# A change to a kernel

A Trainium2 kernel in Tile. Each change is traced through the code before it is run; then its result is given, and at the end why.

## The inputs

From the reference program:

~~~python
D_MODEL = 2048
BATCH = 1
SEQ = 256
DEPTH = 2
MEM_LEN = 256
N_BRANCH = 4
BRANCH_W = 1024
POOL_GROUPS = 4
POOL_WINDOWS = (2, 4, 8, 16)
POOL_GW = BRANCH_W // POOL_GROUPS
MLA_HEADS = 8
Q_LORA = 512
KV_LORA = 512
QK_NOPE = 128
QK_ROPE = 64
QK_HEAD = QK_NOPE + QK_ROPE
V_HEAD = 128
ROPE_THETA = 10000.0
CONV_W = 3
XATTN_HEADS = 4
XATTN_HEAD_DIM = BRANCH_W // XATTN_HEADS
Q_BLOCK = 128
EPS = 1e-6
IN_SPLITS = (BRANCH_W, BRANCH_W, Q_LORA, KV_LORA, QK_ROPE, BRANCH_W, BRANCH_W, BRANCH_W, BRANCH_W, BRANCH_W, BRANCH_W, BRANCH_W, N_BRANCH * D_MODEL)
N_IN = 9 * BRANCH_W + Q_LORA + KV_LORA + QK_ROPE + N_BRANCH * D_MODEL
kernel_name = 'hybrid_gated_pool_mla_conv_memxattn'
_drawn_inputs = setup_inputs
def setup_inputs(seed: int = 0) -> dict:
    key = jax.random.key(seed)
    ks = jax.random.split(key, 24)
    f32 = jnp.float32
    def nrm(k, shape, scale):
        return jax.random.normal(k, shape, f32) * scale
    def gain(k, shape):
        return 1.0 + 0.02 * jax.random.normal(k, shape, f32)
    offs = jax.random.randint(ks[2], (BATCH, 1), 0, 4096, dtype=jnp.int32)
    positions = offs + jnp.arange(SEQ, dtype=jnp.int32)[None, :]
    return {
        'x': nrm(ks[0], (BATCH, SEQ, D_MODEL), 1.0),
        'mem': nrm(ks[1], (BATCH, MEM_LEN, D_MODEL), 1.0),
        'positions': positions,
        'norm_g': gain(ks[3], (DEPTH, D_MODEL)),
        'w_in': nrm(ks[4], (DEPTH, D_MODEL, N_IN), D_MODEL ** -0.5),
        'gate_b': nrm(ks[5], (DEPTH, N_BRANCH * D_MODEL), 0.02),
        'pool_w': nrm(ks[6], (DEPTH, POOL_GROUPS, POOL_GW, POOL_GW), POOL_GW ** -0.5),
        'pool_scale': gain(ks[7], (DEPTH, BRANCH_W)),
        'q_a_norm_g': gain(ks[8], (DEPTH, Q_LORA)),
        'kv_a_norm_g': gain(ks[9], (DEPTH, KV_LORA)),
        'w_uq': nrm(ks[10], (DEPTH, Q_LORA, MLA_HEADS * QK_HEAD), Q_LORA ** -0.5),
        'w_ukv': nrm(ks[11], (DEPTH, KV_LORA, MLA_HEADS * (QK_NOPE + V_HEAD)), KV_LORA ** -0.5),
        'mla_q_norm_g': gain(ks[12], (DEPTH, QK_HEAD)),
        'mla_k_norm_g': gain(ks[13], (DEPTH, QK_HEAD)),
        'conv_w': nrm(ks[14], (DEPTH, CONV_W, BRANCH_W), CONV_W ** -0.5),
        'mem_norm_g': gain(ks[15], (DEPTH, D_MODEL)),
        'w_mem_kv': nrm(ks[16], (DEPTH, D_MODEL, 2 * BRANCH_W), D_MODEL ** -0.5),
        'xattn_q_norm_g': gain(ks[17], (DEPTH, XATTN_HEAD_DIM)),
        'xattn_k_norm_g': gain(ks[18], (DEPTH, XATTN_HEAD_DIM)),
        'w_branch': nrm(ks[19], (DEPTH, N_BRANCH, BRANCH_W, D_MODEL), BRANCH_W ** -0.5),
        'w_out': nrm(ks[20], (DEPTH, D_MODEL, D_MODEL), D_MODEL ** -0.5),
    }
def setup_inputs(seed=0):
    import zlib
    import numpy as np
    out = dict(_drawn_inputs(seed))
    spreads = {}
    factors = {'gate_b': 8.0,
     'pool_scale': 7.44,
     'q_a_norm_g': 8.0,
     'kv_a_norm_g': 8.0,
     'mla_q_norm_g': 8.0,
     'mla_k_norm_g': 8.0,
     'mem_norm_g': 8.0,
     'xattn_q_norm_g': 8.0,
     'xattn_k_norm_g': 8.0}
    for name, (base, spread) in spreads.items():
        noise = np.random.default_rng([zlib.crc32(name.encode()), seed]).standard_normal(out[name].shape)
        drawn = base * np.exp(spread * noise) if base else spread * noise
        out[name] = __import__('jax').numpy.asarray(drawn.astype(out[name].dtype))
    for name, factor in factors.items():
        out[name] = (out[name] * factor).astype(out[name].dtype)
    return out
~~~

## The kernel

This version passes the check below. Parts that the changes do not touch are left out, as marked.

~~~python
import math
from contextlib import ExitStack
import numpy as np
import concourse.bass as bass
import concourse.tile as tile
from concourse import mybir
from concourse._compat import with_exitstack
F32 = mybir.dt.float32
F32R = mybir.dt.float32r
I32 = mybir.dt.int32
AF = mybir.ActivationFunctionType
ALU = mybir.AluOpType
AX = mybir.AxisListType
P = 128
CK = 2
D = 2048
S = 256
DEPTH = 2
KT = D // P
EPS = 1e-6
WINDOWS = (2, 4, 8, 16)
OFF = {
# ... lines 23 to 25 left out
VEC_ROWS = {
# ... lines 27 to 29 left out
NVEC = 76
# ... lines 31 to 33 left out
BRANCH_OF = {"pool": 0, "mla": 1, "conv": 2, "mem": 3}
def shape_consts():
    c = np.zeros((P, NCONST), np.float32)
    c[:, C_ID : C_ID + P] = np.eye(P, dtype=np.float32)
    q = np.arange(P)[:, None]
    k = np.arange(P)[None, :]
    diag = np.where(k <= q, 0.0, -1e30).astype(np.float32)
    c[:, C_MASK : C_MASK + P] = diag
    c[:, C_MASK + 2 * P : C_MASK + 3 * P] = diag
    t = np.arange(16)
    for g, w in enumerate(WINDOWS):
        c[:, C_FIX + 16 * g : C_FIX + 16 * (g + 1)] = (w / np.minimum(t + 1, w)).astype(np.float32)
# ... lines 46 to 51 stand in the diff
        num = 2 ** (e + 60)
        two_pi = 6283185307179586476925286766559005768394338798750211641949889
        frac = (num * 10**60 // two_pi) % 2**60
        f = frac / 2.0**60
        if f > 0.5:
            f -= 1.0
        hi = round(f * 4096) / 4096.0
        parts.append((hi, f - hi))
# ... lines 60 to 76 stand in the diff
    uid = [0]
    def nm(s):
# ... lines 79 to 85 stand in the diff
        return msp.tile([P, 512], F32, tag="ms", name=nm("ms"))
# ... lines 87 to 127 stand in the diff
        return v.rearrange("(o n) -> o n", o=1).broadcast_to([P, v.shape[0]])
    def gcol(vec, name, i):
        c = VEC_ROWS[name][0] + i
        return vec["gt"][:, c : c + 1]
    def rsqrt_mean(ss, n, inv_d):
        w = sp.tile([P, 5, n], F32, tag=f"rs{n}", name=nm("rs"), bufs=12)
        v, y, a, sh, y2 = (w[:, i, :] for i in range(5))
        V.tensor_scalar(v, ss, inv_d, EPS, ALU.mult, ALU.add)
        V.tensor_scalar(sh.bitcast(I32), v.bitcast(I32), 1, None, ALU.logical_shift_right)
        V.tensor_scalar(y.bitcast(I32), sh.bitcast(I32), -1.0, float(0x5F3759DF), ALU.mult, ALU.add)
        for _ in range(3):
            V.scalar_tensor_tensor(a, y, -0.5, y, ALU.mult, ALU.mult)
            V.tensor_tensor(a, a, v, ALU.mult)
            V.scalar_tensor_tensor(y2, a, 1.5, y, ALU.add, ALU.mult)
# ... lines 142 to 152 stand in the diff
        pool = [t2("rt") for _ in range(6)]
        used = [0]
        def w64(s):
            i = used[0]
# ... lines 157 to 161 left out
        def rint(src, scale):
            r = w64("ri")
            V.tensor_scalar(r, src, scale, None, ALU.mult)
            r2 = w64("ri")
# ... lines 166 to 169 left out
        parts = turn_parts()
        s_hi = cp.tile([P, 2, 32], F32, name="s_hi")
        s_lo = cp.tile([P, 2, 32], F32, name="s_lo")
        for n, i in enumerate((2, 1, 0)):
# ... lines 174 to 177 left out
            hi, lo = parts[i]
# ... lines 179 to 203 left out
    def rope(dst, src, nh, tabs):
        w = t2("rp")
        m1, m2 = (w[:, 256 * i : 256 * i + 128 * nh].rearrange("p (t h a b) -> p t h a b", t=2, h=nh, a=2) for i in range(2))
        for t in range(2):
            shp = [P, nh, 2, 32]
            c = tabs["cos"][:, t : t + 1, :].unsqueeze(1).broadcast_to(shp)
            s = tabs["sin"][:, t : t + 1, :].unsqueeze(1).broadcast_to(shp)
            s4 = src[t].rearrange("p h (a b) -> p h a b", a=2)
            V.tensor_tensor(m1[:, t], s4, c, ALU.mult)
            V.tensor_tensor(m2[:, t], s4, s, ALU.mult)
# ... lines 214 to 238 stand in the diff
                    T.matmul(ps[:, t, :n], hh, hi[:, k, :], start=kk == 0, stop=False)
                    T.matmul(ps[:, t, :n], hh, lo[:, k, :], start=False, stop=False)
                    T.matmul(ps[:, t, :n], hl, hi[:, k, :], start=False, stop=kk == kt - 1)
        return ps
# ... lines 243 to 257 stand in the diff
        V.tensor_tensor(dst, ps[:, :, :S], tmp, ALU.add)
    def split(o, src):
        A.copy(o[:, :, 0, :], src)
        V.tensor_tensor(o[:, :, 1, :], src, o[:, :, 0, :].bitcast(F32), ALU.subtract)
    def transposed_operands(src, gname, vec, ntile):
        outs = []
        for f0 in range(0, ntile, 2):
            ps = ms()
            pv = ps.rearrange("p (j s) -> p j s", j=2)
# ... lines 267 to 270 left out
            if gname is None:
                split(o, pv)
            else:
                for j in range(2):
                    g = gcol(vec, gname, f0 + j)
                    A.activation(o[:, j, 0, :], pv[:, j, :], AF.Copy, scale=g)
                    V.scalar_tensor_tensor(
                        o[:, j, 1, :], pv[:, j, :], g, o[:, j, 0, :].bitcast(F32), ALU.mult, ALU.subtract
# ... lines 279 to 341 stand in the diff
                for i in range(2):
                    for t in range(2):
# ... lines 344 to 355 stand in the diff
            A.activation(sg, z[:, sl, :], AF.Sigmoid)
            V.tensor_tensor(z[:, sl, :], z[:, sl, :], sg, ALU.mult)
        return z
    def softmax_rows(src, dst, spans, r, nr):
        n = len(spans)
        w = small(4 * n, "smx").rearrange("p (i n) -> p i n", i=4)
        mx, nb, sm, rec = (w[:, i, :] for i in range(4))
        for i, (a, b) in enumerate(spans):
            V.tensor_reduce(mx[:, i : i + 1], src[:, a:b], AX.X, ALU.max)
        V.scalar_tensor_tensor(nb, mx, -1.0, r, ALU.mult, ALU.mult)
        for i, (a, b) in enumerate(spans):
            A.activation(
                dst[:, a:b], src[:, a:b], AF.Exp, bias=nb[:, i : i + 1], scale=r[:, i : i + 1], accum_out=sm[:, i : i + 1]
            )
# ... lines 370 to 399 stand in the diff
            q = xq[hd // 2]
            f0 = 2 * (hd % 2)
            ps = ms()
            for t in range(2):
                for n in range(2):
                    T.matmul(
                        ps[:, t * S : (t + 1) * S], q[:, f0 + n, t * P : (t + 1) * P], kT[:, 2 * hd + n, :],
                        start=n == 0, stop=n == 1,
                    )
            pb = tp.tile([P, 512], F32, tag="pb", name=nm("pb"), bufs=2)
# ... lines 410 to 427 left out
    def gated_out(parts_a, parts_b):
        outs = []
        for a, b in zip(parts_a, parts_b):
            for i in range(2):
                sl = slice(2 * i, 2 * i + 2)
                V.tensor_tensor(a[:, sl, :], a[:, sl, :], b[:, sl, :], ALU.mult)
                o = opnd()
                split(o, a[:, sl, :])
# ... lines 436 to 442 stand in the diff
        r = rsqrt_mean(ss, 2, 1.0 / 512)
        cq = t4("cqn")[:, :1024].rearrange("p (t c) -> p t c", t=2)
# ... lines 445 to 453 stand in the diff
        for t in range(2):
            sumsq(ss[:, t : t + 1], ck[:, t, :512], 512)
            sumsq(kss[:, t : t + 1], ck[:, t, 512:], 64)
        r = rsqrt_mean(ss, 2, 1.0 / 512)
        for t in range(2):
            V.tensor_scalar(ck[:, t, :512], ck[:, t, :512], r[:, t : t + 1], None, ALU.mult)
        ckT = transposed_operands(ck, "kv_a_norm_g", vec, 4)
        krg = t2("krg")[:, :128].rearrange("p (t c) -> p t c", t=2)
        for t in range(2):
            V.tensor_tensor(krg[:, t, :], ck[:, t, 512:], vec["gk"][:, P:], ALU.mult)
# ... lines 464 to 505 stand in the diff
                T.transpose(pt[:, h, t * P : (t + 1) * P], qg[:, t, h, :P], ident)
        A.copy(qT, pt)
        pt = ms().rearrange("p (j s) -> p j s", j=2)
        for h in range(2):
            for t in range(2):
                T.transpose(pt[:, h, t * P : (t + 1) * P], kn[:, t, h, :], ident)
        V.tensor_copy(kT, pt)
        pt = ms().rearrange("p (j s) -> p j s", j=2)
        for i in range(2):
# ... lines 515 to 520 stand in the diff
            rs = slice(64 * h, 64 * (h + 1))
            for t in range(2):
                o = ps[:, 0:P] if t == 0 else ps[:, P : 3 * P]
                nk = P * (t + 1)
                T.matmul(o, qT[:, h, t * P : (t + 1) * P], kT[:, h, :nk], start=True, stop=False)
                T.matmul(o, rT[rs, 0, t * P : (t + 1) * P], rT[rs, 1, :nk], start=False, stop=True)
            sm = tp.tile([P, 512], F32, tag="pb", name=nm("sm"), bufs=2)[:, :384]
# ... lines 528 to 536 left out
            T.matmul(po[:, :S], vt[:, 0, h, :], pT[:, :S], start=True, stop=False)
            T.matmul(po[:, P:S], vt[:, 1, h, :], pT[:, 2 * P : 3 * P], start=False, stop=True)
            yf = t2("yf")[:, :S]
            V.tensor_tensor(yf, po[:, :S], smz[:, (2 * hp + h) % 4, :], ALU.mult)
            A.copy(y[:, h, 0, :], yf)
            V.tensor_tensor(y[:, h, 1, :], yf, y[:, h, 0, :].bitcast(F32), ALU.subtract)
        ys.append(y)
# ... lines 544 to 551 stand in the diff
                nc.gpsimd.memset(v[:, :, :16], 0.0)
                fm_sum(v[:, :, 16:], ps)
                s = v
                sh = 1
                while sh < w:
                    n = t4("ps")[:, :544].rearrange("p (n s) -> p n s", n=2)
                    a = 2 * sh - 1
                    V.tensor_tensor(n[:, :, a:], s[:, :, a:], s[:, :, a - sh : 272 - sh], ALU.add)
                    s = n
                    sh *= 2
                fix = cst[:, C_FIX + 16 * g : C_FIX + 16 * (g + 1)].unsqueeze(1).broadcast_to([P, 2, 16])
                V.tensor_tensor(s[:, :, 16:32], s[:, :, 16:32], fix, ALU.mult)
                V.scalar_tensor_tensor(s[:, :, 16:], s[:, :, 16:], 1.0 / w, v[:, :, 16:], ALU.mult, ALU.subtract)
                o = opnd()
# ... lines 566 to 575 stand in the diff
                for j in range(2):
                    for k in range(2):
                        fm_tile(ps, j, hi, lo, mixed[g], k, 2 * i + k, j * P, k == 0, k == 1)
                y = t2("yp").rearrange("p (n s) -> p n s", n=2)
# ... lines 580 to 584 left out
                o = opnd()
                split(o, y)
                ys.append(o)
        return ys
    def conv_branch(l, vec, h):
# ... lines 590 to 600 stand in the diff
            y = cc
            for n in range(4):
                w = [gcol(vec, "conv_w", 8 * j + 4 * b + n) for j in range(3)]
                V.tensor_scalar(y[:, n, :], u[:, n, 0:S], w[0], None, ALU.mult)
# ... lines 605 to 615 stand in the diff
        bi = BRANCH_OF[branch]
        mT = []
        for e in range(4):
# ... lines 619 to 629 stand in the diff
            else:
                V.tensor_tensor(g, g, pb, ALU.mult)
                V.tensor_tensor(mg, mg, g, ALU.add)
            if last:
# ... lines 634 to 663 stand in the diff
        y_pool = pool_branch(l, vec, h)
        gates(l, h, y_mem, "mem", merged, False, False)
        y_conv = conv_branch(l, vec, h)
# ... lines 667 to 680 stand in the diff
    import concourse.tile as _tile
# ... lines 682 to 695 stand in the diff
    with _tile.TileContext(nc) as tc:
        tile_hybrid_trunk(tc, *args)
    r = _run(nc, [arrays], core_ids=[0])
    got = tuple(r.results[0][f"out_{i}_dram"] for i in range(len(_OUTS)))
    return got[0]
~~~

## The check

Each version is built for the chip and then run in the instruction-level simulator with its race detector on. The run must end, and the outputs must be finite and agree with the reference within bounds. A version can fail by a data race, a semaphore race, a deadlock, NaN or inf, wrong values, a read of memory that it has not written, or a refusal by the build. The simulator fills memory that was never written with NaN and refuses most reads of bytes that still belong to an earlier tile. Tile gives a tile its slot at its first write; tiles of one tag take their slots in the order in which the code first writes them, while other ready work may be reordered; a deadlock over slots is found when the kernel is built.

## Change 1, to the kernel above

~~~diff
--- before.py
+++ after.py
@@ -46,6 +46,35 @@
     c[:, C_INV : C_INV + 32] = (10000.0 ** (-np.arange(0, 64, 2) / 64.0)).astype(np.float32)
     c[:, C_ONE : C_ONE + 2] = 1.0
     return c
+def weight_plan():
+    plan, off = {}, 0
+    def add(name, c0, n, nk, kt):
+        nonlocal off
+        plan[name, c0] = (off, n, nk, kt)
+        off += P * kt * n
+    def fm(name):
+        for b in range(4):
+            add("in", OFF[name] + 256 * b, 256, 4, KT)
+    for e in range(4):
+        add("mem_kv", 512 * e, 512, 2, KT)
+    add("in", OFF["cq"], 512, 2, KT)
+    for b in range(2):
+        add("in", OFF["ckv"] + 288 * b, 288, 2, KT)
+    fm("xq")
+    for hp in range(4):
+        add("uq", 384 * hp, 384, 2, 4)
+        add("ukv", 512 * hp, 512, 2, 4)
+    for name in ("mz", "xz", "pv", "pz", "cc", "cx", "cb", "cz"):
+        fm(name)
+    for b in range(2):
+        add("pool", 512 * b, 256, 4, 4)
+    for bi in range(4):
+        for e in range(4):
+            add("in", OFF["gate"] + bi * D + 512 * e, 512, 2, KT)
+            add(f"br{bi}", 512 * e, 512, 2, 8)
+    for e in range(4):
+        add("out", 512 * e, 512, 2, KT)
+    return plan, off
 def turn_parts():
     parts = []
     for e in (0, 12, 24):
@@ -60,17 +89,15 @@
     return parts
 @with_exitstack
 def tile_hybrid_trunk(
-    ctx: ExitStack, tc: tile.TileContext, x, mem, positions, norm_g, w_in, gate_b, pool_w, pool_scale,
-    q_a_norm_g, kv_a_norm_g, w_uq, w_ukv, mla_q_norm_g, mla_k_norm_g, conv_w, mem_norm_g, w_mem_kv,
-    xattn_q_norm_g, xattn_k_norm_g, w_branch, w_out, consts, out,
+    ctx: ExitStack, tc: tile.TileContext, x, xT, mem, memT, positions, vectors, mla_g, gate_b, weights, consts, out,
 ):
     nc = tc.nc
     V, A, T = nc.vector, nc.scalar, nc.tensor
     cp = ctx.enter_context(tc.tile_pool(name="cp", bufs=1))
-    big = ctx.enter_context(tc.tile_pool(name="big", bufs=1))
+    big = ctx.enter_context(tc.tile_pool(name="big", bufs=2))
     wp = ctx.enter_context(tc.tile_pool(name="wp", bufs=1))
     op = ctx.enter_context(tc.tile_pool(name="op", bufs=16))
-    tp = ctx.enter_context(tc.tile_pool(name="tp", bufs=5))
+    tp = ctx.enter_context(tc.tile_pool(name="tp", bufs=7))
     sp = ctx.enter_context(tc.tile_pool(name="sp", bufs=4))
     accp = ctx.enter_context(tc.tile_pool(name="accp", bufs=3, space=bass.MemoryType.PSUM))
     msp = ctx.enter_context(tc.tile_pool(name="msp", bufs=2, space=bass.MemoryType.PSUM))
@@ -79,7 +106,7 @@
         uid[0] += 1
         return f"{s}{uid[0]}"
     def t4(s):
-        return tp.tile([P, 1088], F32, tag="t4", name=nm(s))
+        return tp.tile([P, 1152], F32, tag="t4", name=nm(s))
     def acc():
         return accp.tile([P, 2, 512], F32, tag="acc", name=nm("acc"))
     def ms():
@@ -87,41 +114,27 @@
     def small(n, s="sm"):
         return sp.tile([P, n], F32, tag=f"s{n}", name=nm(s), bufs=12)
     def t2(s):
-        return tp.tile([P, 512], F32, tag="t2", name=nm(s), bufs=8)
+        return tp.tile([P, 512], F32, tag="t2", name=nm(s), bufs=7)
     def opnd():
         return op.tile([P, 2, 2, S], F32R, tag="op", name=nm("op"))
     cst = cp.tile([P, NCONST], F32, name="cst")
-    nc.scalar.dma_start(cst, consts)
     ident = cst[:, C_ID : C_ID + P]
     mask = cst[:, C_MASK : C_MASK + 3 * P]
     ones = cst[:, C_ONE : C_ONE + 1]
-    xs = big.tile([P, 2, D], F32, name="xs")
-    xv = x[0].rearrange("(t p) d -> p t d", p=P)
-    for b in range(4):
-        nc.sync.dma_start(xs[:, :, 512 * b : 512 * (b + 1)], xv[:, :, 512 * b : 512 * (b + 1)])
-    vec_aps = {
-        "norm_g": norm_g, "mem_norm_g": mem_norm_g, "pool_scale": pool_scale, "q_a_norm_g": q_a_norm_g,
-        "kv_a_norm_g": kv_a_norm_g, "xattn_q_norm_g": xattn_q_norm_g, "xattn_k_norm_g": xattn_k_norm_g,
-    }
+    plan, _ = weight_plan()
+    x1d = ctx.enter_context(tc.tile_pool(name="dr", bufs=1, space=bass.MemoryType.DRAM)).tile([P, 2, D], F32, name="x1d")
     def load_vectors(l):
-        rows = tp.tile([P, P], F32, tag="vrow", name=nm("vrow"), bufs=1)
-        for name, (r0, n) in VEC_ROWS.items():
-            if name == "conv_w":
-                src = conv_w[l].rearrange("j (r c) -> (j r) c", c=P)
-            else:
-                src = vec_aps[name][l].rearrange("(r c) -> r c", c=P)
-            nc.scalar.dma_start(rows[r0 : r0 + n, :], src)
-        ps = ms()
-        T.transpose(ps[:, :NVEC], rows[:NVEC, :], ident[:NVEC, :NVEC])
         gt = cp.tile([P, NVEC], F32, name=f"gt{l}")
-        V.tensor_copy(gt, ps[:, :NVEC])
+        nc.scalar.dma_start(gt, vectors[l])
+        return gt
+    def derived_vectors(l, gt):
         gx = cp.tile([P, 2], F32, name=f"gx{l}")
         a, b = VEC_ROWS["xattn_q_norm_g"][0], VEC_ROWS["xattn_k_norm_g"][0]
         V.tensor_tensor(gx, gt[:, a : a + 2], gt[:, b : b + 2], ALU.mult)
         gq = cp.tile([P, 192], F32, name=f"gq{l}")
         gk = cp.tile([P, 192], F32, name=f"gk{l}")
-        nc.scalar.dma_start(gq, bcast_rows(mla_q_norm_g[l]))
-        nc.scalar.dma_start(gk, bcast_rows(mla_k_norm_g[l]))
+        nc.sync.dma_start(gq, bcast_rows(mla_g[l, 0]))
+        nc.sync.dma_start(gk, bcast_rows(mla_g[l, 1]))
         V.tensor_tensor(gq[:, :P], gq[:, :P], gk[:, :P], ALU.mult)
         return {"gt": gt, "gx": gx, "gq": gq, "gk": gk}
     def bcast_rows(v):
@@ -142,11 +155,11 @@
             y, y2 = y2, y
         return y
     def sumsq(dst, src, width):
-        j = t2("junk")
+        j = tp.tile([P, 512], F32, tag="junk", name=nm("junk"), bufs=1)
         A.activation(j[:, :width], src, AF.Square, accum_out=dst)
     def rope_tables():
         pos = cp.tile([P, 2], I32, name="pos")
-        nc.scalar.dma_start(pos, positions[0].rearrange("(t p) -> p t", p=P), allow_slow_non_contiguous=True)
+        nc.sync.dma_start(pos, positions[0].rearrange("(t p) -> p t", p=P), allow_slow_non_contiguous=True)
         posf = cp.tile([P, 2], F32, name="posf")
         V.tensor_copy(posf, pos)
         tabs = {}
@@ -214,25 +227,24 @@
         d5 = dst.rearrange("p t h (a b) -> p t h a b", a=2)
         V.tensor_tensor(d5[:, :, :, 0, :], m1[:, :, :, 0, :], m2[:, :, :, 1, :], ALU.subtract)
         V.tensor_tensor(d5[:, :, :, 1, :], m1[:, :, :, 1, :], m2[:, :, :, 0, :], ALU.add)
-    def wchunk(src, nk, n):
-        raw = wp.tile([P, CK * 512], F32, tag="raw", name=nm("raw"), bufs=4)
-        hi = wp.tile([P, CK * 512], F32R, tag="hi", name=nm("hi"), bufs=3)
-        lo = wp.tile([P, CK * 512], F32R, tag="lo", name=nm("lo"), bufs=3)
+    def wchunks(l, name, c0):
+        off, n, nk, kt = plan[name, c0]
         m = nk * n
-        dst = raw[:, :m]
-        nc.sync.dma_start(dst.rearrange("p (k n) -> p k n", n=n), src)
-        A.copy(hi[:, :m], raw[:, :m])
-        V.tensor_tensor(lo[:, :m], raw[:, :m], hi[:, :m].bitcast(F32), ALU.subtract)
-        return hi[:, :m].rearrange("p (k n) -> p k n", n=n), lo[:, :m].rearrange("p (k n) -> p k n", n=n)
-    def wload(w2d, k0, nk, c0, n):
-        return wchunk(w2d[k0 * P : (k0 + nk) * P, c0 : c0 + n].rearrange("(k p) n -> p k n", p=P), nk, n)
-    def tm_block(lhs, w2d, c0, n, kt):
+        for k0 in range(0, kt, nk):
+            raw = wp.tile([P, 1024], F32, tag="raw", name=nm("raw"), bufs=4)
+            hi = wp.tile([P, 1024], F32R, tag="hi", name=nm("hi"), bufs=3)
+            lo = wp.tile([P, 1024], F32R, tag="lo", name=nm("lo"), bufs=3)
+            o = off + P * n * k0
+            nc.sync.dma_start(raw[:, :m], weights[l, o : o + P * m].rearrange("(p m) -> p m", p=P))
+            A.copy(hi[:, :m], raw[:, :m])
+            V.tensor_tensor(lo[:, :m], raw[:, :m], hi[:, :m].bitcast(F32), ALU.subtract)
+            yield k0, nk, kt, n, *(w[:, :m].rearrange("p (k n) -> p k n", n=n) for w in (hi, lo))
+    def tm_block(lhs, l, name, c0):
         ps = acc()
-        for k0 in range(0, kt, CK):
-            hi, lo = wload(w2d, k0, CK, c0, n)
-            for k in range(CK):
+        for k0, nk, kt, n, hi, lo in wchunks(l, name, c0):
+            for k in range(nk):
                 kk = k0 + k
-                o = lhs[kk // 2]
+                o = lhs(kk // 2) if callable(lhs) else lhs[kk // 2]
                 for t in range(2):
                     hh = o[:, kk % 2, 0, t * P : (t + 1) * P]
                     hl = o[:, kk % 2, 1, t * P : (t + 1) * P]
@@ -243,15 +255,14 @@
     def fm_tile(ps, j, hi, lo, o, half, k, n0, first, last):
         T.matmul(ps[:, j, :], hi[:, k, n0 : n0 + P], o[:, half].rearrange("p a s -> p (a s)"), start=first, stop=False)
         T.matmul(ps[:, j, :S], lo[:, k, n0 : n0 + P], o[:, half, 0, :], start=False, stop=last)
-    def fm_block(rhs, w2d, c0, kt):
-        slots = [acc(), acc()]
-        for k0 in range(0, kt, CK):
-            hi, lo = wload(w2d, k0, CK, c0, 512)
-            for nt in range(4):
-                for k in range(CK):
+    def fm_block(rhs, l, name, c0):
+        ps = acc()
+        for k0, nk, kt, n, hi, lo in wchunks(l, name, c0):
+            for j in range(2):
+                for k in range(nk):
                     kk = k0 + k
-                    fm_tile(slots[nt // 2], nt % 2, hi, lo, rhs[kk // 2], kk % 2, k, nt * P, kk == 0, kk == kt - 1)
-        return slots
+                    fm_tile(ps, j, hi, lo, rhs[kk // 2], kk % 2, k, j * P, kk == 0, kk == kt - 1)
+        return ps
     def fm_sum(dst, ps):
         tmp = t2("fmt").rearrange("p (n s) -> p n s", n=2)
         A.copy(tmp, ps[:, :, S:])
@@ -279,63 +290,97 @@
                     )
             outs.append(o)
         return outs
-    def row_rstd(src):
+    def rows_rstd(blocks):
         parts = small(8, "ssp")
-        for b in range(4):
-            for t in range(2):
-                sumsq(parts[:, 4 * t + b : 4 * t + b + 1], src[:, t, 512 * b : 512 * (b + 1)], 512)
+        for b, blk in enumerate(blocks):
+            for t in range(2):
+                sumsq(parts[:, 4 * t + b : 4 * t + b + 1], blk[:, t, :], 512)
         ss = small(2, "ss")
         V.tensor_reduce(ss, parts.rearrange("p (t b) -> p t b", t=2), AX.X, ALU.add)
-        return rsqrt_mean(ss, 2, 1.0 / D)
-    def normed_operands(src, gname, vec, in_place):
-        r = row_rstd(src)
+        r = cp.tile([P, 2], F32, name=nm("rstd"))
+        V.tensor_copy(r, rsqrt_mean(ss, 2, 1.0 / D))
+        return r
+    def load_rows(src, q):
+        sv = src.rearrange("(t p) d -> p t d", p=P)
+        for b in range(4):
+            blk = t4("row")[:, :1024].rearrange("p (t c) -> p t c", t=2)
+            q.dma_start(blk, sv[:, :, 512 * b : 512 * (b + 1)])
+            yield blk
+    def scaled_split(o, j, src, g):
+        A.activation(o[:, j, 0, :], src, AF.Copy, scale=g)
+        V.scalar_tensor_tensor(o[:, j, 1, :], src, g, o[:, j, 0, :].bitcast(F32), ALU.mult, ALU.subtract)
+    def first_operands(vec, r):
+        pr = ms()
+        for t in range(2):
+            T.transpose(pr[:, t * P : (t + 1) * P], r[:, t : t + 1].broadcast_to([P, P]), ident)
+        rb = t2("rb")[:, :S]
+        V.tensor_copy(rb, pr[:, :S])
         outs = []
-        for b in range(4):
-            sl = slice(512 * b, 512 * (b + 1))
-            if in_place:
-                blk = src[:, :, sl]
-            else:
-                blk = t4("nx")[:, :1024].rearrange("p (t c) -> p t c", t=2)
-            V.tensor_scalar(blk[:, 0, :], src[:, 0, sl], r[:, 0:1], None, ALU.mult)
-            A.activation(blk[:, 1, :], src[:, 1, sl], AF.Copy, scale=r[:, 1:2])
+        for f0 in range(0, KT, 4):
+            xt = t4("xt")[:, :1024].rearrange("p (k s) -> p k s", k=4)
+            nc.sync.dma_start(xt, xT[:, f0 : f0 + 4, :])
+            V.tensor_tensor(xt, xt, rb.unsqueeze(1).broadcast_to([P, 4, S]), ALU.mult)
+            for i in (0, 2):
+                o = opnd()
+                for j in range(2):
+                    scaled_split(o, j, xt[:, i + j, :], gcol(vec, "norm_g", f0 + i + j))
+                outs.append(o)
+        return outs
+    def normed_operands(blocks, vec):
+        r = rows_rstd(blocks)
+        outs = []
+        for b, blk in enumerate(blocks):
+            V.tensor_scalar(blk[:, 0, :], blk[:, 0, :], r[:, 0:1], None, ALU.mult)
+            A.activation(blk[:, 1, :], blk[:, 1, :], AF.Copy, scale=r[:, 1:2])
             for f0 in (0, 2):
-                ps = ms()
-                pv = ps.rearrange("p (j s) -> p j s", j=2)
+                pv = ms().rearrange("p (j s) -> p j s", j=2)
                 for j in range(2):
                     for t in range(2):
                         T.transpose(pv[:, j, t * P : (t + 1) * P], blk[:, t, (f0 + j) * P : (f0 + j + 1) * P], ident)
                 o = opnd()
                 for j in range(2):
-                    g = gcol(vec, gname, 4 * b + f0 + j)
-                    A.activation(o[:, j, 0, :], pv[:, j, :], AF.Copy, scale=g)
-                    V.scalar_tensor_tensor(
-                        o[:, j, 1, :], pv[:, j, :], g, o[:, j, 0, :].bitcast(F32), ALU.mult, ALU.subtract
-                    )
+                    scaled_split(o, j, pv[:, j, :], gcol(vec, "norm_g", 4 * b + f0 + j))
                 outs.append(o)
         return outs
-    def mem_operands(vec):
-        m = big.tile([P, 2, D], F32, tag="mm", name=nm("mem"))
-        mv = mem[0].rearrange("(t p) d -> p t d", p=P)
-        for b in range(2):
-            nc.sync.dma_start(m[:, :, 1024 * b : 1024 * (b + 1)], mv[:, :, 1024 * b : 1024 * (b + 1)])
-        return normed_operands(m, "mem_norm_g", vec, True)
-    def mem_kv(l, memn):
+    def mem_operands(gt):
+        made = {}
+        c0 = VEC_ROWS["mem_norm_g"][0]
+        def get(i):
+            if i not in made:
+                f0 = 2 * i
+                mt = t2("mt").rearrange("p (k s) -> p k s", k=2)
+                nc.sync.dma_start(mt, memT[:, f0 : f0 + 2, :])
+                made[i] = opnd()
+                for j in range(2):
+                    scaled_split(made[i], j, mt[:, j, :], gt[:, c0 + f0 + j : c0 + f0 + j + 1])
+            return made[i]
+        return get
+    def mem_kv(l, memn, rmem):
         kv = big.tile([P, 16, S], F32, tag="mm", name=nm("kvm"))
         kT = kv[:, :8, :]
         vv = kv[:, 8:, :].rearrange("p (t c) s -> p t (c s)", t=2)
+        r = rmem
         for j in range(2):
-            ps = tm_block(memn, w_mem_kv[l], 512 * j, 512, KT)
+            ps = tm_block(memn, l, "mem_kv", 512 * j)
+            if r is None:
+                nc.sync.dma_start(cst, consts)
+                r = rows_rstd(list(load_rows(mem[0], nc.sync)))
             ss = small(4, "ssk")
+            sc = small(4, "ssc")
             for t in range(2):
                 for h in range(2):
                     sumsq(ss[:, 2 * t + h : 2 * t + h + 1], ps[:, t, 256 * h : 256 * (h + 1)], 256)
-            r = rsqrt_mean(ss, 4, 1.0 / 256)
+                tt = slice(2 * t, 2 * t + 2)
+                V.tensor_scalar(ss[:, tt], ss[:, tt], r[:, t : t + 1], r[:, t : t + 1], ALU.mult, ALU.mult)
+            rk = rsqrt_mean(ss, 4, 1.0 / 256)
             kn = t4("kn")[:, :1024].rearrange("p (t c) -> p t c", t=2)
             for t in range(2):
+                tt = slice(2 * t, 2 * t + 2)
+                V.tensor_scalar(sc[:, tt], rk[:, tt], r[:, t : t + 1], None, ALU.mult)
                 for h in range(2):
                     c = 2 * t + h
                     V.tensor_scalar(
-                        kn[:, t, 256 * h : 256 * (h + 1)], ps[:, t, 256 * h : 256 * (h + 1)], r[:, c : c + 1], None, ALU.mult
+                        kn[:, t, 256 * h : 256 * (h + 1)], ps[:, t, 256 * h : 256 * (h + 1)], sc[:, c : c + 1], None, ALU.mult
                     )
             for f0 in (0, 2):
                 pt = ms().rearrange("p (j s) -> p j s", j=2)
@@ -344,12 +389,14 @@
                         T.transpose(pt[:, i, t * P : (t + 1) * P], kn[:, t, (f0 + i) * P : (f0 + i + 1) * P], ident)
                 A.copy(kT[:, 4 * j + f0 : 4 * j + f0 + 2, :], pt)
         for j in range(2):
-            ps = tm_block(memn, w_mem_kv[l], 1024 + 512 * j, 512, KT)
-            A.copy(vv[:, :, 512 * j : 512 * (j + 1)], ps)
-        return kT, vv
-    def silu_block(slots):
+            ps = tm_block(memn, l, "mem_kv", 1024 + 512 * j)
+            for t in range(2):
+                A.activation(vv[:, t, 512 * j : 512 * (j + 1)], ps[:, t, :], AF.Copy, scale=r[:, t : t + 1])
+        return kT, vv, r
+    def silu_block(h, l, c0):
         z = t4("z")[:, :1024].rearrange("p (n s) -> p n s", n=4)
-        for i, ps in enumerate(slots):
+        for i in range(2):
+            ps = fm_block(h, l, "in", c0 + 256 * i)
             sl = slice(2 * i, 2 * i + 2)
             fm_sum(z[:, sl, :], ps)
             sg = t2("sg").rearrange("p (n s) -> p n s", n=2)
@@ -370,30 +417,34 @@
         V.reciprocal(rec, sm)
         for i, (a, b) in enumerate(spans):
             V.tensor_scalar(dst[:, a:b], dst[:, a:b], rec[:, i : i + 1], None, ALU.mult)
-    def xattn(l, vec, h, kT, vv):
+    def xattn_q(l, vec, h):
         xq = []
         rq = []
+        pending = []
+        def finish(sq, q, i):
+            pr = ms()
+            for t in range(2):
+                for n in range(2):
+                    T.matmul(pr[:, t : t + 1], sq[:, n, t * P : (t + 1) * P], ones, start=n == 0, stop=n == 1)
+            r = rsqrt_mean(pr[:, :2], 2, 1.0 / 256)
+            r2 = cp.tile([P, 2], F32, tag="rq", name=nm("rq"), bufs=4)
+            V.tensor_scalar(r2, r, 1.0 / 16, None, ALU.mult)
+            rq.append(r2)
+            for n in range(2):
+                V.tensor_scalar(q[:, 2 * i + n, :], q[:, 2 * i + n, :], vec["gx"][:, n : n + 1], None, ALU.mult)
         for b in range(2):
-            slots = fm_block(h, w_in[l], OFF["xq"] + 512 * b, KT)
             q = t4("xq")[:, :1024].rearrange("p (n s) -> p n s", n=4)
-            for i, ps in enumerate(slots):
+            for i in range(2):
+                ps = fm_block(h, l, "in", OFF["xq"] + 512 * b + 256 * i)
                 sl = slice(2 * i, 2 * i + 2)
                 fm_sum(q[:, sl, :], ps)
                 sq = t2("sq").rearrange("p (n s) -> p n s", n=2)
                 A.activation(sq, q[:, sl, :], AF.Square)
-                pr = ms()
-                for t in range(2):
-                    for n in range(2):
-                        T.matmul(
-                            pr[:, t : t + 1], sq[:, n, t * P : (t + 1) * P], ones, start=n == 0, stop=n == 1
-                        )
-                r = rsqrt_mean(pr[:, :2], 2, 1.0 / 256)
-                r2 = cp.tile([P, 2], F32, tag="rq", name=nm("rq"), bufs=4)
-                V.tensor_scalar(r2, r, 1.0 / 16, None, ALU.mult)
-                rq.append(r2)
-                for n in range(2):
-                    V.tensor_scalar(q[:, 2 * i + n, :], q[:, 2 * i + n, :], vec["gx"][:, n : n + 1], None, ALU.mult)
+                pending.append((sq, q, i))
+                if len(pending) > 1:
+                    finish(*pending.pop(0))
             xq.append(q)
+        finish(*pending.pop(0))
         return xq, rq
     def xattn_heads(xq, rq, kT, vv):
         for hd in range(4):
@@ -436,7 +487,7 @@
                 outs.append(o)
         return outs
     def latents(l, vec, h, tabs):
-        ps = tm_block(h, w_in[l], OFF["cq"], 512, KT)
+        ps = tm_block(h, l, "in", OFF["cq"])
         ss = small(2, "ssq")
         for t in range(2):
             sumsq(ss[:, t : t + 1], ps[:, t, :], 512)
@@ -445,9 +496,9 @@
         V.tensor_scalar(cq[:, 0, :], ps[:, 0, :], r[:, 0:1], None, ALU.mult)
         A.activation(cq[:, 1, :], ps[:, 1, :], AF.Copy, scale=r[:, 1:2])
         cqT = transposed_operands(cq, "q_a_norm_g", vec, 4)
-        ck = tp.tile([P, 2, 576], F32, tag="ck", name=nm("ck"), bufs=1)
+        ck = t4("ck").rearrange("p (t c) -> p t c", t=2)
         for b in range(2):
-            ps = tm_block(h, w_in[l], OFF["ckv"] + 288 * b, 288, KT)
+            ps = tm_block(h, l, "in", OFF["ckv"] + 288 * b)
             A.copy(ck[:, :, 288 * b : 288 * (b + 1)], ps[:, :, :288])
         ss = small(2, "sskv")
         kss = cp.tile([P, 2], F32, tag="kss", name=nm("kss"), bufs=2)
@@ -464,42 +515,43 @@
         krr = cp.tile([P, 2, 1, 64], F32, tag="krr", name=nm("krr"), bufs=2)
         rope(krr, [krg[:, t : t + 1, :] for t in range(2)], 1, tabs)
         return cqT, ckT, krr, kss
-    def mla_pair(l, vec, hp, cqT, ckT, krr, kss, tabs, smz, ys):
-        psq = tm_block(cqT, w_uq[l], 384 * hp, 384, 4)
-        pskv = tm_block(ckT, w_ukv[l], 512 * hp, 512, 4)
+    def mla_project(l, vec, hp, cqT, ckT, krr, kss, tabs, mw):
+        s = hp % 2
+        qT, kT, rT = (mw[:, 1536 * s + 512 * i : 1536 * s + 512 * (i + 1)].rearrange("p (a b) -> p a b", a=2) for i in range(3))
+        vt = mw[:, 3072 + 512 * s : 3584 + 512 * s].rearrange("p (t h c) -> p t h c", t=2, h=2)
+        psq = tm_block(cqT, l, "uq", 384 * hp)
         ssq = small(4, "ssq4")
         ssk = small(4, "ssk4")
-        for t in range(2):
+        qg = t4("qg")[:, :768].rearrange("p (t h c) -> p t h c", t=2, h=2)
+        kn = t2("kn").rearrange("p (t h c) -> p t h c", t=2, h=2)
+        rr = t2("rr").rearrange("p (i t h c) -> p i t h c", i=2, t=2, h=2)
+        for t in range(2):
+            V.tensor_tensor(
+                qg[:, t], psq[:, t, :384].rearrange("p (h c) -> p h c", h=2),
+                vec["gq"].unsqueeze(1).broadcast_to([P, 2, 192]), ALU.mult,
+            )
             for h in range(2):
                 c = 2 * t + h
-                sumsq(ssk[:, c : c + 1], pskv[:, t, 256 * h : 256 * h + P], P)
                 sumsq(ssq[:, c : c + 1], psq[:, t, 192 * h : 192 * (h + 1)], 192)
-        for t in range(2):
+        pskv = tm_block(ckT, l, "ukv", 512 * hp)
+        for t in range(2):
+            pk = pskv[:, t, :].rearrange("p (h c) -> p h c", h=2)
+            V.tensor_copy(kn[:, t], pk[:, :, :P])
+            A.copy(vt[:, t], pk[:, :, P:])
+            for h in range(2):
+                c = 2 * t + h
+                sumsq(ssk[:, c : c + 1], kn[:, t, h, :], P)
             V.tensor_scalar(ssk[:, 2 * t : 2 * t + 2], ssk[:, 2 * t : 2 * t + 2], kss[:, t : t + 1], None, ALU.add)
         rk = rsqrt_mean(ssk, 4, 1.0 / 192)
         rq = rsqrt_mean(ssq, 4, 1.0 / 192)
         rqs = small(4, "rqs")
         V.tensor_scalar(rqs.rearrange("p (h t) -> p t h", h=2), rq.rearrange("p (t h) -> p t h", t=2), 192 ** -0.5, None, ALU.mult)
-        qg = t4("qg")[:, :768].rearrange("p (t h c) -> p t h c", t=2, h=2)
-        for t in range(2):
-            V.tensor_tensor(
-                qg[:, t], psq[:, t, :384].rearrange("p (h c) -> p h c", h=2),
-                vec["gq"].unsqueeze(1).broadcast_to([P, 2, 192]), ALU.mult,
-            )
-        kk = t4("kk")
-        kn = kk[:, :512].rearrange("p (t h c) -> p t h c", t=2, h=2)
-        vt = kk[:, 512:1024].rearrange("p (t h c) -> p t h c", t=2, h=2)
-        rr = t2("rr").rearrange("p (i t h c) -> p i t h c", i=2, t=2, h=2)
-        for t in range(2):
-            pk = pskv[:, t, :].rearrange("p (h c) -> p h c", h=2)
-            A.copy(vt[:, t], pk[:, :, P:])
+        for t in range(2):
             for h in range(2):
                 c = 2 * t + h
-                V.tensor_scalar(kn[:, t, h, :], pk[:, h, :P], rk[:, c : c + 1], None, ALU.mult)
+                V.tensor_scalar(kn[:, t, h, :], kn[:, t, h, :], rk[:, c : c + 1], None, ALU.mult)
                 V.tensor_scalar(rr[:, 1, t, h, :], krr[:, t, 0, :], rk[:, c : c + 1], None, ALU.mult)
         rope(rr[:, 0], [qg[:, t, :, P:] for t in range(2)], 2, tabs)
-        qkr = tp.tile([P, 3, 2, S], F32, tag="qkr", name=nm("qkr"), bufs=1)
-        qT, kT, rT = (qkr[:, i] for i in range(3))
         pt = ms().rearrange("p (j s) -> p j s", j=2)
         for h in range(2):
             for t in range(2):
@@ -515,6 +567,9 @@
             for t in range(2):
                 T.transpose(pt[:, i, t * P : (t + 1) * P], rr[:, i, t].rearrange("p h c -> p (h c)"), ident)
         A.copy(rT, pt)
+        return qT, kT, rT, vt, rqs
+    def mla_attend(hp, state, smz, ys):
+        qT, kT, rT, vt, rqs = state
         y = opnd()
         for h in range(2):
             ps = ms()
@@ -544,8 +599,8 @@
     def pool_branch(l, vec, h):
         mixed = []
         for b in range(2):
-            slots = fm_block(h, w_in[l], OFF["pv"] + 512 * b, KT)
-            for i, ps in enumerate(slots):
+            for i in range(2):
+                ps = fm_block(h, l, "in", OFF["pv"] + 512 * b + 256 * i)
                 g = 2 * b + i
                 w = WINDOWS[g]
                 v = t4("pv")[:, :544].rearrange("p (n s) -> p n s", n=2)
@@ -566,10 +621,9 @@
                 split(o, s[:, :, 16:])
                 mixed.append(o)
         ys = []
-        pw = pool_w[l].rearrange("g (k p) n -> p (g k) n", p=P)
         for b in range(2):
-            hi, lo = wchunk(pw[:, 4 * b : 4 * b + 4, :], 4, 256)
-            sz = silu_block(fm_block(h, w_in[l], OFF["pz"] + 512 * b, KT))
+            sz = silu_block(h, l, OFF["pz"] + 512 * b)
+            (_, _, _, _, hi, lo), = wchunks(l, "pool", 512 * b)
             for i in range(2):
                 g = 2 * b + i
                 ps = acc()
@@ -590,11 +644,13 @@
         ys = []
         for b in range(2):
             cc = t4("cc")[:, :1024].rearrange("p (n s) -> p n s", n=4)
-            for i, ps in enumerate(fm_block(h, w_in[l], OFF["cc"] + 512 * b, KT)):
+            for i in range(2):
+                ps = fm_block(h, l, "in", OFF["cc"] + 512 * b + 256 * i)
                 fm_sum(cc[:, 2 * i : 2 * i + 2, :], ps)
             u = t4("u")[:, :1032].rearrange("p (n s) -> p n s", n=4)
             nc.gpsimd.memset(u[:, :, :2], 0.0)
-            for i, ps in enumerate(fm_block(h, w_in[l], OFF["cx"] + 512 * b, KT)):
+            for i in range(2):
+                ps = fm_block(h, l, "in", OFF["cx"] + 512 * b + 256 * i)
                 sl = slice(2 * i, 2 * i + 2)
                 fm_sum(u[:, sl, 2:], ps)
                 V.tensor_tensor(u[:, sl, 2:], u[:, sl, 2:], cc[:, sl, :], ALU.mult)
@@ -605,11 +661,12 @@
                 V.scalar_tensor_tensor(y[:, n, :], u[:, n, 1 : S + 1], w[1], y[:, n, :], ALU.mult, ALU.add)
                 V.scalar_tensor_tensor(y[:, n, :], u[:, n, 2 : S + 2], w[2], y[:, n, :], ALU.mult, ALU.add)
             bb = t4("cb")[:, :1024].rearrange("p (n s) -> p n s", n=4)
-            for i, ps in enumerate(fm_block(h, w_in[l], OFF["cb"] + 512 * b, KT)):
+            for i in range(2):
+                ps = fm_block(h, l, "in", OFF["cb"] + 512 * b + 256 * i)
                 sl = slice(2 * i, 2 * i + 2)
                 fm_sum(bb[:, sl, :], ps)
                 V.tensor_tensor(y[:, sl, :], y[:, sl, :], bb[:, sl, :], ALU.mult)
-            sz = silu_block(fm_block(h, w_in[l], OFF["cz"] + 512 * b, KT))
+            sz = silu_block(h, l, OFF["cz"] + 512 * b)
             ys += gated_out([y], [sz])
         return ys
     def gates(l, h, ys, branch, merged, first, last):
@@ -619,11 +676,11 @@
             c0 = bi * D + 512 * e
             gb = tp.tile([P, 512], F32, tag="gb", name=nm("gb"), bufs=2)
             nc.sync.dma_start(gb, bcast_rows(gate_b[l, c0 : c0 + 512]))
-            pg = tm_block(h, w_in[l], OFF["gate"] + c0, 512, KT)
+            pg = tm_block(h, l, "in", OFF["gate"] + c0)
             g = t4("g")[:, :1024].rearrange("p (t c) -> p t c", t=2)
             V.tensor_tensor(g, pg, gb.unsqueeze(1).broadcast_to([P, 2, 512]), ALU.add)
             A.activation(g, g, AF.Sigmoid)
-            pb = tm_block(ys, w_branch[l, bi], 512 * e, 512, 8)
+            pb = tm_block(ys, l, f"br{bi}", 512 * e)
             mg = merged[:, :, 512 * e : 512 * (e + 1)]
             if first:
                 V.tensor_tensor(mg, g, pb, ALU.mult)
@@ -634,30 +691,52 @@
                 mT += transposed_operands(mg, None, None, 4)
         return mT
     def out_proj(l, mT):
+        blocks = []
+        xv = x[0].rearrange("(t p) d -> p t d", p=P) if l == 0 else x1d
         for e in range(4):
-            ps = tm_block(mT, w_out[l], 512 * e, 512, KT)
-            xe = xs[:, :, 512 * e : 512 * (e + 1)]
+            sl = slice(512 * e, 512 * (e + 1))
+            xe = t4("xe")[:, :1024].rearrange("p (t c) -> p t c", t=2)
+            nc.sync.dma_start(xe, xv[:, :, sl])
+            ps = tm_block(mT, l, "out", 512 * e)
             V.tensor_tensor(xe, xe, ps, ALU.add)
             if l == DEPTH - 1:
-                nc.sync.dma_start(out[0].rearrange("(t p) d -> p t d", p=P)[:, :, 512 * e : 512 * (e + 1)], xe)
-    vecs = [load_vectors(l) for l in range(DEPTH)]
-    tabs = rope_tables()
-    memn = None
+                nc.sync.dma_start(out[0].rearrange("(t p) d -> p t d", p=P)[:, :, sl], xe)
+            else:
+                nc.sync.dma_start(x1d[:, :, sl], xe)
+            blocks.append(xe)
+        return blocks
+    gts = [load_vectors(0)]
+    memn = mem_operands(gts[0])
+    vecs, tabs, h, rmem, blocks = [], None, None, None, None
     for l in range(DEPTH):
+        if l == 0:
+            kT, vv, rmem = mem_kv(l, memn, None)
+            gts.append(load_vectors(1))
+            vecs = [derived_vectors(i, gts[i]) for i in range(DEPTH)]
+            h = first_operands(vecs[0], rows_rstd(list(load_rows(x[0], nc.sync))))
+            tabs = rope_tables()
+        else:
+            h = normed_operands(blocks, vecs[l])
+            kT, vv, rmem = mem_kv(l, memn, rmem)
         vec = vecs[l]
-        h = normed_operands(xs, "norm_g", vec, False)
-        if memn is None:
-            memn = mem_operands(vec)
-        kT, vv = mem_kv(l, memn)
         cqT, ckT, krr, kss = latents(l, vec, h, tabs)
-        xq, rq = xattn(l, vec, h, kT, vv)
-        y_mla = []
-        for half in range(2):
-            smz = silu_block(fm_block(h, w_in[l], OFF["mz"] + 512 * half, KT))
-            for hp in (2 * half, 2 * half + 1):
-                mla_pair(l, vec, hp, cqT, ckT, krr, kss, tabs, smz, y_mla)
+        xq, rq = xattn_q(l, vec, h)
+        mw = big.tile([P, 4096], F32, tag="mm", name=nm("mw"))
+        y_mla, st = [], {}
+        def project(hp):
+            st[hp] = mla_project(l, vec, hp, cqT, ckT, krr, kss, tabs, mw)
+        project(0)
+        project(1)
+        smz = silu_block(h, l, OFF["mz"])
+        mla_attend(0, st[0], smz, y_mla)
+        project(2)
+        mla_attend(1, st[1], smz, y_mla)
+        smz = silu_block(h, l, OFF["mz"] + 512)
+        project(3)
+        mla_attend(2, st[2], smz, y_mla)
+        mla_attend(3, st[3], smz, y_mla)
         o = xattn_heads(xq, rq, kT, vv)
-        sz = [silu_block(fm_block(h, w_in[l], OFF["xz"] + 512 * b, KT)) for b in range(2)]
+        sz = [silu_block(h, l, OFF["xz"] + 512 * b) for b in range(2)]
         y_mem = gated_out(o, sz)
         merged = big.tile([P, 2, D], F32, tag="mm", name=f"merged{l}")
         gates(l, h, y_mla, "mla", merged, True, False)
@@ -667,14 +746,32 @@
         gates(l, h, y_pool, "pool", merged, False, False)
         mT = gates(l, h, y_conv, "conv", merged, False, True)
         if l + 1 < DEPTH:
-            memn = mem_operands(vecs[l + 1])
-        out_proj(l, mT)
-_INS = [
-    "x", "mem", "positions", "norm_g", "w_in", "gate_b", "pool_w", "pool_scale", "q_a_norm_g", "kv_a_norm_g",
-    "w_uq", "w_ukv", "mla_q_norm_g", "mla_k_norm_g", "conv_w", "mem_norm_g", "w_mem_kv", "xattn_q_norm_g",
-    "xattn_k_norm_g", "w_branch", "w_out",
-]
+            memn = mem_operands(gts[l + 1])
+            for i in range(8):
+                memn(i)
+        blocks = out_proj(l, mT)
 _OUTS = [((1, 256, 2048), "float32")]
+def packed_weights(inputs):
+    plan, total = weight_plan()
+    out = np.empty((DEPTH, total), np.float32)
+    for l in range(DEPTH):
+        mats = {
+            "in": inputs["w_in"][l], "mem_kv": inputs["w_mem_kv"][l], "uq": inputs["w_uq"][l], "ukv": inputs["w_ukv"][l],
+            "out": inputs["w_out"][l],
+        }
+        for bi in range(4):
+            mats[f"br{bi}"] = inputs["w_branch"][l, bi]
+        for (name, c0), (off, n, nk, kt) in plan.items():
+            if name == "pool":
+                blk = inputs["pool_w"][l, c0 // 256 : c0 // 256 + 2].reshape(kt * P, n)
+            else:
+                blk = mats[name][:, c0 : c0 + n]
+            blk = blk.reshape(kt // nk, nk, P, n).transpose(0, 2, 1, 3)
+            out[l, off : off + P * kt * n] = blk.reshape(-1)
+    return out
+def packed_vectors(inputs):
+    rows = [np.asarray(inputs[name]).reshape(DEPTH, n, P) for name, (_, n) in VEC_ROWS.items()]
+    return np.ascontiguousarray(np.concatenate(rows, axis=1).transpose(0, 2, 1))
 def kernel(**inputs):
     import numpy as _np
     import concourse.bacc as _bacc
@@ -682,14 +779,20 @@
     from concourse import mybir as _mybir
     from concourse.bass_utils import run_bass_kernel_spmd as _run
     nc = _bacc.Bacc("TRN2", target_bir_lowering=False, num_devices=1)
+    inputs = {k: _np.asarray(v) for k, v in inputs.items()}
+    def columns(a):
+        return a[0].T.reshape(KT, P, S).transpose(1, 0, 2)
+    given = {
+        "x": inputs["x"], "xT": columns(inputs["x"]), "mem": inputs["mem"], "memT": columns(inputs["mem"]),
+        "positions": inputs["positions"], "vectors": packed_vectors(inputs),
+        "mla_g": _np.stack([inputs["mla_q_norm_g"], inputs["mla_k_norm_g"]], axis=1),
+        "gate_b": inputs["gate_b"], "weights": packed_weights(inputs), "consts": shape_consts(),
+    }
     arrays, args = {}, []
-    for name in _INS:
-        a = _np.ascontiguousarray(inputs[name])
+    for name, a in given.items():
+        a = _np.ascontiguousarray(a)
         arrays[f"in_{name}_dram"] = a
         args.append(nc.dram_tensor(f"in_{name}_dram", a.shape, _mybir.dt.from_np(a.dtype), kind="ExternalInput").ap())
-    c = shape_consts()
-    arrays["in_consts_dram"] = c
-    args.append(nc.dram_tensor("in_consts_dram", c.shape, _mybir.dt.from_np(c.dtype), kind="ExternalInput").ap())
     for i, (shape, dtype) in enumerate(_OUTS):
         dt = _mybir.dt.from_np(_np.dtype(dtype))
         args.append(nc.dram_tensor(f"out_{i}_dram", shape, dt, kind="ExternalOutput").ap())
~~~

### Trace

1. The hunks in order, as alterations only.
   - `weight_plan`: host table of (offset, n, nk, kt).
   - Signature and pools: `big` bufs 1→2, `tp` 5→7. `t4` becomes 1152 wide, `t2` bufs 8→7, and `junk` gets its own tag with bufs 1.
   - `cst` load moves into `mem_kv`, `xs` goes, DRAM tile `x1d` arrives, and `gt` comes packed.
   - `wchunks`, `tm_block`, `fm_block`: linear weights; `fm_block` uses one `acc` for 256 columns.
   - `rows_rstd`, `load_rows`, `first_operands`, `normed_operands`, lazy `mem_operands`, and `mem_kv` with late scaling.
   - `xattn_q` with `pending`; `ck` in `t4`; MLA split into `mla_project` and `mla_attend` over `mw`.
   - Pool, conv, gate and output callers; the driver; host packing.

2. SBUF space, changed terms in bytes per partition.
   - Before: t4 5×4352=21760, t2 8×2048=16384, vrow 512, ck 4608, qkr 6144, total 49408.
   - After: t4 7×4608=32256, t2 14336, junk 2048, total 48640.
   - `big` before: `xs` 16384 plus `mm` 16384. After: `mm` 2×16384, the same.
   - `cp` gains three `rstd` tiles of 8 bytes, even padded far below the 768 saved. The passing total is not exceeded.
   - PSUM stays at 3×2+2=8 banks.

3. Weight indexing. The host writes `blk.reshape(kt // nk, nk, P, n).transpose(0, 2, 1, 3)`, so chunk c starts at off + c·P·nk·n. The kernel reads `o = off + P * n * k0`.
   - "mem_kv" with nk=2, n=512: k0=0 gives off, k0=2 gives off+131072=off+P·1024, and k0=14 gives off+917504, the eighth and last chunk.
   - "in" feature blocks: nk=4, n=256, m=1024, k0=0,4,8,12.
   - ckv: m=576. uq: m=768, k0=0,2.
   - Pool: key 512·b, `c0 // 256`=2b, two groups of 256 rows give kt·P=512, and `2 * i + k` picks group i, half k.
   - Are all keys present? Gate looks up OFF["gate"]+bi·D+512e and the plan adds exactly that. The eight `fm` names plus xq cover every `fm_block` call at 256 steps. The keys close.

4. `fm_block` in PSUM. `ps[:, j, :]` is 512 fp32, so each j has its own bank. For j=0, kk=0 starts; for j=1, kk=0 starts another bank. Could the second start clear the first group's bits? The Trainium skill's PSUM page says a `first_mm` clears only the bank holding its output, on the quadrants written. At kk=0 the hi matmul sets bits over all 512 columns and the lo matmul adds on :S. Later chunks add in both banks, and kk=15 stops. In `finish`, t=0 completes n=0,1 before t=1 starts in the shared bank, so a clear harms no open sum.

5. Who writes `cst` before its first reader? `load_vectors` no longer transposes. `mem_operands` reads `gt`, written by `nc.scalar.dma_start(gt, vectors[l])`. The first `ident` use is the `kn` transpose in `mem_kv` j=0, after `nc.sync.dma_start(cst, consts)` in the same pass. `ones`, the mask and the inverse frequencies come later. This closes.

6. Vectors. `packed_vectors` gives [DEPTH, P, 76]. The conv reshape makes row 8j+r, matching `8 * j + 4 * b + n`. The `VEC_ROWS` offsets are left out; only an ordering of that dict unlike its offsets could break this, and the printed lines show none. Widths 16+16+8+4+4+2+2+24=76 agree with NVEC.

7. Memory normalisation moved behind the matmul. The operand is mem·g; token row t·128+p is scaled by r[p,t]. Sum of squares is multiplied by r twice before `rsqrt_mean(ss, 4, 1.0 / 256)`, so EPS enters at the same point. `sc` is rk·r on columns 2t..2t+1, and `kn` uses c=2t+h. V is scaled with r[:, t]. `rmem` depends only on `mem`, and layer 1 takes its gain from `gts[1]`. Algebra agrees.

8. `rows_rstd` keeps r in `cp` (bufs 1) with a fresh name each time. Do they share one slot? `gt0` and `gt1` also come from one line of `cp` with different names, and both stay live in a version that passes, so distinct names get distinct slots. `rmem` survives.

9. `first_operands`. Transposing `r[:, t : t + 1].broadcast_to([P, P])` puts r[j,t] in column t·P+j on every partition, which is the scale wanted for xT. Is the step-0 SBUF read legal? Dim 0 still steps one row and only the free step is 0, so the SBUF page's partition rule holds. `columns` gives [P, KT, S], and `f0 + i + j` runs 0..15, eight operands. `scaled_split` has one SBUF tensor pair starting at partition 0.

10. Operand slots, 16.
   - Layer 0: memn 8 plus h 8 =16; the first `cqT` waits on `mem_kv` readers, all earlier in code.
   - MLA: h 8, cqT 2, ckT 2, y_mla 4 =16. y_mem reuses cqT and ckT after `project(3)`.
   - Last gate: at e=2, h 8 + y_conv 4 + mT 6 =18. Is that a cycle? The blocked split needs h released by e=3's matmuls, which do not need mT. They may be scheduled past it with acc, weights, gb and a t4 slot available. Its demand is as before: only the two ms tiles are held.
   - The new `memn(i)` calls first write after mT: mT 8 + memn 8 =16. Their `mt` loads may occupy t2, but neither the last gate nor mT splits take t2. Layer 1's h follows `out_proj`, which frees mT. No cycle.

11. t4 and t2 slots.
   - `load_rows` holds 4 of 7 t4.
   - During MLA: xq 2, smz 1, qg 1.
   - `out_proj` holds 4 `xe`, then `normed_operands` consumes them; the following `kn` takes a fifth.
   - `rope_tables` takes at most 6 t2; even with `rb` still held that is at most 7.
   - `pending` keeps one extra `sq` beside `fmt` and the next `sq`.
   - In `mla_project`: kn, rr and rp. All within bounds.
   - `rqs` on tag s4: few allocations fall between project and attend, against 12.

12. `mw`. s=0 uses columns 0..1535, s=1 uses 1536..3071, vt 3072..3583 and 3584..4095. Does `project(2)` overwrite pair 0 too soon? `mla_attend(0, ...)` is earlier, and Tile records that read before the write. `project(3)` likewise follows attend(1). The two `mm` slots hold kvm and mw; `merged` first writes after both are finished. In layer 1 kvm takes one slot while merged0's last transposes precede it in code, and mw1 follows.
   - `mla_attend` unpacks qT, kT, rT, vt, rqs. Part of its body is left out; the printed lines use only these and its arguments.

13. MLA values. `kn` is copied raw, ssk is summed from it, kss added, then scaled in place by rk: the old product. ssq reads unscaled psq. `ck` is 1152/2=576 per t, so `512:` is 64 wide.

14. Residual through DRAM. Layer 0 writes `xe` to `x1d`, then layer 1 scales the same blocks in place. Can scaling beat the store's read? The DMA page requires waiting on the completion semaphore. Tile tracks the tile's DMA reader as WAR, and `x1d` as a pool tile gives RAW for the reload. All four column slices are written before the read. The order closes.

15. `xattn_q`: `finish` runs 0,1,2 in the loop and 3 after it, so `rq` keeps order; `sq` is taken before q is scaled. `first`/`last` gate paths are otherwise unchanged, and the argument order of `given` matches the signature.

16. Nothing found leads to a failure. The riskiest access is the two-slot `mw` reuse together with the full operand pool. It is closed by `mla_attend(0, st[0], smz, y_mla)` before `project(2)` and by the 8+8 count in step 10. Remaining doubt lies in the unseen `VEC_ROWS` order and slot scheduling at the last gate. The forecast is that the version passes.

Verdict before the run: it passes the check (chance of passing: 84 in 100).

### Result

The version passed the check.

## Why change 1 passed

A near version deadlocked:

~~~text
DeadlockException: Deadlock detected!
Tile gb792_4264 (needed by I-4265, InstDMACopy from kernel.py::670) is waiting for a slot of tag 'gb' of pool 'tp' (bufs=2); all of that tag's slots are held by gb712_3816, gb752_4040.
Tile mw363_2030 (needed by I-2121, InstTensorCopy from kernel.py::532) is waiting for a slot of tag 'mm' of pool 'big' (bufs=1); all of that tag's slots are held by kvm17_144.
Tile acc433_2360 (needed by I-2367, InstMatmult from kernel.py::257) is waiting for a slot of tag 'acc' of pool 'accp' (bufs=3); all of that tag's slots are held by acc380_2083, acc398_2195, acc414_2247.
[cut]
~~~

From that version to this one (the hunks that bear on the fault; 12 others are left out):

~~~diff
--- before.py
+++ after.py
@@ -95,5 +95,5 @@
     V, A, T = nc.vector, nc.scalar, nc.tensor
     cp = ctx.enter_context(tc.tile_pool(name="cp", bufs=1))
-    big = ctx.enter_context(tc.tile_pool(name="big", bufs=1))
+    big = ctx.enter_context(tc.tile_pool(name="big", bufs=2))
     wp = ctx.enter_context(tc.tile_pool(name="wp", bufs=1))
     op = ctx.enter_context(tc.tile_pool(name="op", bufs=16))
~~~

The easiest place to break is tag `mm`. `mem_kv` fills `kvm`. `xattn_heads(xq, rq, kT, vv)` reads it only after all four `project` and `mla_attend` calls, and those calls write and read `mw`, a tile of the same tag. Two such tiles must therefore live at once, and `big = ... bufs=2` gives them two slots.

The near version has `bufs=1`. Its message names the pair: `mw363_2030` waits for tag `mm`, whose only slot is held by `kvm17_144`. The waiting instruction is one that writes `mw`; in the code of this version the first write to `mw` is `A.copy(vt[:, t], pk[:, :, P:])` in `mla_project`, and line 532 of the near version is not printed. `kvm` cannot be freed early. Its last readers in `xattn_heads` need `ms` and `pb` tiles, and `mla_attend` takes tiles of those tags first in code order. The rule, from the stated check, is that tiles of one tag are first written in code order. The `acc` and `gb` waits are likely consequences of the same block.

With two slots, `merged` first writes after the last uses of both `kvm` and `mw`, and layer 1's `kvm` and `mw` follow in turn. The space is there because `xs`, 16384 bytes, left the same pool. The near version's failure is found at build, so it yields no program for a chip.

The trace in hindsight. The forecast was right. Step 12 decided it: it gives `kvm` and `mw` the two `mm` slots and places `merged` after both. It does not say that `kvm` is still read after `mw` is written, which is why one slot would not do. Step 2's totals recount to 49408 before and 48640 after.

Step 6 rested on the left-out `VEC_ROWS` offsets, step 11 partly on left-out lines of `rope_tables`, and step 12 on the left-out body of `mla_attend`. The pass settles, for the simulator, the row order and, at the build, the last gate's 18 operands against 16 slots.

To carry over. When a new long-lived tile joins an existing tag, check whether the older tile is still read after the new one is first written. If so, count the tag's slots against both, since later readers may queue behind the new tile's users on other tags.
